# A change to a kernel

A Trainium2 kernel in raw Bass. Each change is traced through the code before it is run; then its result is given, and at the end why.

## The inputs

From the reference program:

~~~python
D_MODEL = 1024
BATCH = 1
SEQ = 512
DEPTH = 1
A_HEADS = 4
A_HEAD_DIM = 128
IDX_HEADS = 8
IDX_DIM = 64
TOPK_MAX = 256
B_HEADS = 4
B_KEY_DIM = 128
B_VAL_DIM = 128
B_CHUNK = 64
C_HEADS = 4
C_Q_RANK = 384
C_KV_RANK = 256
C_NOPE = 128
C_ROPE = 64
C_V = 128
ROPE_THETA = 10000.0
REL_BUCKETS = 32
REL_MAX_DIST = 128
D_FF = -(-8 * D_MODEL // (3 * 256)) * 256
QBLOCK = 128
EPS = 1e-6
N_BRANCH = 3
NEG_BIG = -1e30
LB_FLOOR = 1e-30
A_WIDTH = A_HEADS * A_HEAD_DIM
B_WIDTH = B_HEADS * B_VAL_DIM
C_WIDTH = C_HEADS * C_V
IN_SPLITS = (A_HEADS * A_HEAD_DIM, A_HEAD_DIM, A_HEAD_DIM,
             IDX_HEADS * IDX_DIM, IDX_DIM, IDX_HEADS,
             B_HEADS * B_KEY_DIM, B_HEADS * B_KEY_DIM,
             B_HEADS * B_VAL_DIM, B_HEADS * B_VAL_DIM,
             C_Q_RANK, C_KV_RANK, C_ROPE,
             N_BRANCH * D_MODEL)
IN_COLS = sum(IN_SPLITS)
ATTN_WIDTH = 512
N_HEADS = 8
HEAD_DIM = 64
N_KV_GROUPS = 2
HEADS_PER_GROUP = N_HEADS // N_KV_GROUPS
def setup_inputs(seed=0):
    out = dict(first_inputs(seed))
    for name, value in second_inputs(seed + 1).items():
        if name != "x":
            out[name + "_2"] = value
    return out
def setup_inputs(seed=0):
    import zlib
    import numpy as np
    out = dict(_drawn_inputs(seed))
    spreads = {}
    factors = {'mla_q_norm': 8.0,
     'mla_kv_norm': 8.0,
     'hgrn_out_norm': 8.0,
     'attn_norm': 4.16,
     'ffn_norm': 5.251,
     'final_norm': 2.828,
     'b_ada_2': 8.0,
     'norm_g_2': 8.0,
     'q_norm_g_2': 8.0,
     'k_cmp_norm_g_2': 8.0,
     'k_slc_norm_g_2': 8.0,
     'k_win_norm_g_2': 8.0,
     'cmp_pos_k_2': 8.0,
     'cmp_pos_v_2': 8.0,
     'cmp_w1_k_2': 5.345,
     'cmp_w2_k_2': 5.165,
     'ssm_a_re_2': 64.0,
     'ssm_a_im_2': 64.0,
     'ssm_log_dt_2': 64.0,
     'ssm_b_re_2': 64.0,
     'ssm_b_im_2': 64.0,
     'ssm_c_re_2': 64.0,
     'ssm_c_im_2': 64.0,
     'glu_w_2': 3.237,
     'glu_b_2': 180.244}
    for name, (base, spread) in spreads.items():
        noise = np.random.default_rng([zlib.crc32(name.encode()), seed]).standard_normal(out[name].shape)
        drawn = base * np.exp(spread * noise) if base else spread * noise
        out[name] = __import__('jax').numpy.asarray(drawn.astype(out[name].dtype))
    for name, factor in factors.items():
        out[name] = (out[name] * factor).astype(out[name].dtype)
    return out
~~~

## The kernel

This version passes the check below. Parts that the changes do not touch are left out, as marked.

~~~python
import itertools
import math
import numpy as np
import concourse.bass as bass
from concourse import mybir
F32 = mybir.dt.float32
I32 = mybir.dt.int32
BF16 = mybir.dt.bfloat16
F32R = mybir.dt.float32r
ALU = mybir.AluOpType
ACT = mybir.ActivationFunctionType
AX = mybir.AxisListType
P = 128
T = 512
NT = T // P
D = 1024
KD = D // P
# ... lines 18 to 22 left out
FF = 2816
NFF = FF // P
# ... lines 25 to 34 left out
TURN_CHUNKS = ("up_", "ff_", "dow", "wou")
# ... lines 36 to 115 left out
    at = {n: i for i, (n, _) in enumerate(plan())}
# ... lines 117 to 119 left out
    for tag, tiles in (("proj1", PROJ1), ("proj1b", PROJ1B)):
# ... lines 121 to 198 left out
    at, out = 0, {}
# ... lines 200 to 203 left out
class Tally:
    def __init__(self, known):
        self.count, self.known, self.named = {}, known, {}
    def up(self, sem, name=None, by=1):
        n = self.count[sem.name] = self.count.get(sem.name, 0) + by
        if name is not None:
            assert name not in self.named, name
            self.named[name] = n
        return n
    def at(self, name):
        return self.known[name] if self.known is not None else 1
def two_blocks_kernel(nc, wstream, ssm, xT, consts, small, pos_row, pos_col, pos_key, outT, known):
    tally = Tally(known)
    up, at = tally.up, tally.at
    base = {}
    def sb(name, cols, dt=F32):
        base[name] = -(-nc.sbuf_base // 32) * 32
        return nc.alloc_sbuf_tensor(name, [P, cols], dt)
    def rounded(name, cols):
        return nc.alloc_sbuf_tensor_at(f"{name}_r", [P, cols], F32R, offset=base[name])
# ... lines 224 to 226 left out
    tiles = sb("tiles", 22 * T)
    rows = sb("rows", 24 * P)
    wide = sb("wide", 5760)
    work = sb("work", 4608)
# ... lines 231 to 233 left out
    sml = sb("sml", sum(SMALL.values()))
    chosen = sb("chosen", NT * (NT + 1) // 2 * P, BF16)
    prow = sb("prow", T, I32)
    pcol = sb("pcol", NT, I32)
    pkey = sb("pkey", P, I32)
# ... lines 239 to 245 stand in the diff
    ROW = rows[:, 0:NT * 712].rearrange("p (n c) -> p n c", n=NT)
    coff, _ = offsets(CONST)
    soff, _ = offsets(SMALL)
    def con(name):
        a, b = coff[name]
# ... lines 251 to 256 left out
    S = [nc.alloc_psum_tensor(f"score{i}", [P, T], F32) for i in range(2)]
    U = [nc.alloc_psum_tensor(f"turn{i}", [P, T], F32) for i in range(2)]
    O = [nc.alloc_psum_tensor("sum0", [P, T], F32)]
    def part(t, a, n, **shape):
        v = t[:, a:a + n]
        return v.rearrange("p (k t) -> p k t", **shape) if shape else v
    REC_E = [part(work, 0, T), part(work, T, T)]
    REC_QK = [part(work, 2 * T, T), part(work, 3 * T, T)]
    REC_QX, REC_KX, REC_AT = part(work, 4 * T, T), part(work, 5 * T, T), part(work, 6 * T, T)
    REC_X = part(work, 7 * T, 6 * P)
# ... lines 267 to 273 left out
    CQT, CKVT = part(work, 0, 1536, k=3), part(work, 1536, 1024, k=2)
    QPET, KPET = part(work, 2560, 1024, k=2), part(work, 3584, T)
    BIAS = part(wide, 0, 5120, k=4)
    INDEX = [None] + [part(work, n * T, (n + 1) * P) for n in range(1, NT)]
    REL = [part(work, 6 * T + 8 * z, 8).bitcast(BF16) for z in range(3)]
    KEYSTEP = part(work, 6 * T + 64, P)
    def STEPS(g, cols):
        return part(work, 2 * T + g % 8 * P, P).bitcast(BF16)[:, 0:cols]
    BIAS_PARTS = [(0, (0, 1)), (0, (2, 3)), (1, (1, 2)), (1, (3,)), (2, (2, 3)), (3, (3,))]
    LOGITS = [part(work, 4 * T, T), part(work, 5 * T, T)]
    def upto(n):
# ... lines 285 to 291 stand in the diff
    GATE = [part(work, (6 + b) * T, T) for b in range(3)]
    SILU_C, MOD, GAIN2, POSB = stat[:, 192:200], stat[:, 200:224], stat[:, 224:232], stat[:, 232:240]
    R2 = part(wide, 0, NT * 1048, k=NT)
    KT2 = part(rows, 0, 4 * T, k=4)
    def HID(kv):
        return part(rows, 2048 + 128 * (kv == "v"), P, k=2)
    def HROW(kv):
        return part(work, 2 * T + 256 * (kv == "v"), 256)
    CB = part(work, 4 * T, 32 * 2 * NCMP, k=32)
    KC2, VCMP, KCT = part(rows, 2304, 256, k=2), part(rows, 2560, 128), part(rows, 2688, 64)
    CMP_P = part(probs, 0, 4 * NCMP)
    ATT = part(work, 0, 4 * T, k=NT)
    def K2(i):
        return part(work, 4 * T + i * T, T, k=NT)
    GB = [part(wide, 4712 + 32 * z, 32, k=NT) for z in range(3)]
    KCRAW = part(work, 0, P)
    GLUB = stat[:, 236:240]
    SSM_W = tiles[:, 14 * T:18 * T]
    BB = [SSM_W[:, 1024 * z:1024 * z + 512].rearrange("p (c n) -> p c n", c=4) for z in range(2)]
    CC = [SSM_W[:, 1024 * z + 512:1024 * z + 1024].rearrange("p (k t) -> p k t", k=16) for z in range(2)]
    def SSM(name, j=0):
        name = name + str(j % 2) if name in ("sr", "si", "sin", "cos", "br", "bi") else name
        i = ["t1", "t2", "wr", "wi", "sr0", "sr1", "si0", "si1", "turns", "sin0", "sin1", "cos0", "cos1",
             "br0", "br1", "bi0", "bi1"].index(name)
        return part(work, i * T, T) if i < 9 else part(rows, (i - 9) * T, T) if i < 15 else TL[:, i + 3, :]
    SC = {n: stat[:, 240 + 16 * i:256 + 16 * i] for i, n in enumerate(
# ... lines 318 to 322 left out
    gemm_full, gemm_done = sem("gemm_full"), sem("gemm_done")
    score_full, score_done = sem("score_full"), sem("score_done")
    turn_full, turn_done = sem("turn_full"), sem("turn_done")
    sum_full, sum_done = sem("sum_full"), sem("sum_done")
    steps_used = sem("steps_used")
    act_step, dve_step, pool_step = sem("act_step"), sem("dve_step"), sem("pool_step")
    ssm_in, stored = sem("ssm_in"), sem("stored")
    chunks = plan()
    chunk_at = {n: i for i, (n, _) in enumerate(chunks)}
# ... lines 332 to 337 stand in the diff
        def _(sp):
            sp.dma_start(cst[:, :], consts).then_inc(const_in, 16)
            sp.dma_start(sml[:, :], small).then_inc(small_in, 16)
            sp.dma_start(x_sb[:, :], xT).then_inc(x_in, 16)
            sp.dma_start(prow[:, :], pos_row).then_inc(small_in, 16)
            sp.dma_start(pcol[:, :], pos_col).then_inc(small_in, 16)
            sp.dma_start(pkey[:, :], pos_key).then_inc(small_in, 16)
            for i, (name, cols) in enumerate(chunks):
                if name == "proj2_0":
                    sp.wait_ge(turn_full, at("used down_7"))
# ... lines 348 to 354 stand in the diff
            sp.dma_start(outT, x_sb[:, :]).then_inc(stored, 16)
            sp.wait_ge(stored, 16)
        @block.tensor
        def _(pe):
            seen, sums = set(), [0]
            def have(name):
                if name not in seen:
                    seen.add(name)
                    i = chunk_at[name]
                    pe.wait_ge(slot_in[i % SLOTS], 16 * (i // SLOTS + 1))
                return chunk(name)
            def gemm_bank():
                n = tally.count.get("gemm_full", 0)
# ... lines 368 to 370 left out
            def score_bank():
                n = tally.count.get("score_full", 0)
# ... lines 373 to 375 left out
            def turn_bank():
                n = tally.count.get("turn_full", 0)
                if n >= 2:
                    pe.wait_ge(turn_done, n - 1)
                return U[n % 2]
            def sum_bank():
                n = sums[0]
                sums[0] += 1
                if n >= 1:
                    pe.wait_ge(sum_done, n)
                return O[0]
            def product(out, pairs):
# ... lines 388 to 398 stand in the diff
                return mm
            def feature_units(tag, tiles_, acts, to_turn=False):
                full = turn_full if to_turn else gemm_full
                for i, c in enumerate(by_threes(tiles_)):
                    w = have(f"{tag}_{i}").rearrange("p (c k n) -> p c k n", c=len(c), k=KD)
                    for e in range(len(c)):
                        b = turn_bank() if to_turn else gemm_bank()
                        mm = product(b[:, :], [(w[:, e, k, :], acts(k)) for k in range(KD)])
                        mm.then_inc(full, 1)
                        up(full)
                        if e == len(c) - 1:
                            tally.named[f"used {tag}_{i}"] = tally.count[full.name]
                        yield
            def row_units(chunk_name, cols, acts, kt=KD):
                w = have(chunk_name).rearrange("p (k n) -> p k n", k=kt)
                for n in range(NT):
                    b = gemm_bank()
                    mm = product(b[:, 0:cols], [(acts[:, k, n * P:(n + 1) * P], w[:, k, :]) for k in range(kt)])
                    mm.then_inc(gemm_full, 1)
                    up(gemm_full, f"full {chunk_name} {n}")
# ... lines 419 to 421 left out
            def feature_tiles(*a, **k):
                for _ in feature_units(*a, **k):
                    pass
# ... lines 425 to 427 left out
            def square_sums(name, src):
                pe.wait_ge(dve_step, at(f"squares {name}"))
                b = gemm_bank()
                product(b[:, :], [(ones, src[:, k, :]) for k in range(KD)]).then_inc(gemm_full, 1)
                up(gemm_full, f"full sums {name}")
            def turn(name, blocks, ready):
                b = turn_bank()
                pe.wait_ge(*ready)
                for src, r, dst in blocks:
                    mm = pe.transpose(b[0:src.shape[1], dst:dst + r], src, ident[0:r, 0:r])
                mm.then_inc(turn_full, 1)
                up(turn_full, f"full turn {name}")
            def attention(name, heads, query, key, value, width, before, turn_o=True):
                items = [(n, h) for n in range(NT) for h in range(heads)]
                last = len(items)
                for i in range(last + 3):
# ... lines 444 to 455 left out
                    if 1 <= i <= last:
# ... lines 457 to 462 left out
                        mm.then_inc(turn_full, 1)
                        up(turn_full, f"full {name} turn {i - 1}")
                    if 2 <= i <= last + 1:
# ... lines 466 to 468 left out
                        pe.wait_ge(turn_done, at(f"{name} probsT {i - 2}"))
# ... lines 470 to 480 left out
            def rows_out(name, cols, acts, w, kt, used):
                for n in range(NT):
                    b = gemm_bank()
                    product(b[:, 0:cols], [(acts(k)[:, n * P:(n + 1) * P], w(k)) for k in range(kt)]).then_inc(gemm_full, 1)
# ... lines 485 to 487 left out
            pe.wait_ge(dve_step, at("normed attn"))
            feature_tiles("proj1", PROJ1, lambda k: H[:, k, :])
            row_tiles("rows1_av", 200, H)
            pe.wait_ge(gemm_done, at("have ik"))
# ... lines 492 to 501 left out
            for h in range(4):
                q, k = TL[:, 9 + h, :], TL[:, h, :]
                pe.wait_ge(gemm_done, at("have bg"))
                pe.wait_ge(dve_step, at("keys rec"))
                def blocks(name, pairs, ready):
                    b = turn_bank()
                    pe.wait_ge(dve_step, at(ready))
                    for j, (l, r) in enumerate(pairs):
                        mm = pe.matmul(b[:, j * P:(j + 1) * P], l, r, start=True, stop=True)
                    mm.then_inc(turn_full, 1)
# ... lines 512 to 522 left out
                pe.wait_ge(turn_done, at(f"rec weights {h}"))
# ... lines 524 to 534 left out
            pe.wait_ge(turn_done, at("ckvT"))
            w = have("qb").rearrange("p (k n) -> p k n", k=3)
            for j in range(4):
                b = gemm_bank()
                product(b[:, :], [(w[:, k, j * P:(j + 1) * P], CQT[:, k, :]) for k in range(3)]).then_inc(gemm_full, 1)
# ... lines 540 to 543 left out
            for j in range(4):
                b = gemm_bank()
                product(b[:, :], [(w2[:, k, j * P:(j + 1) * P], CKVT[:, k, :]) for k in range(2)]).then_inc(gemm_full, 1)
# ... lines 547 to 552 left out
            pe.wait_ge(turn_done, at("qpeT"))
            pe.wait_ge(gemm_done, at("have vc"))
            def half(t, h):
                return t[64 * (h % 2):64 * (h % 2) + 64]
            attention("mla", 4, lambda h: [TL[:, 5 + h, :], half(QPET[:, h // 2, :], h)],
                      lambda h: [TL[:, h, :], half(KPET, h)],
                      lambda h, j: VC[:, j, h * P:(h + 1) * P], P, lambda n: None)
            pe.wait_ge(dve_step, at("increments"))
            for c_, (key, queries) in enumerate(BIAS_PARTS):
                banks = [turn_bank()]
                if len(queries) == 2:
                    n_ = tally.count["turn_full"] + 1
                    pe.wait_ge(turn_done, n_ - 1)
                    banks.append(U[n_ % 2])
                for g in range(32):
                    pe.wait_ge(dve_step, at(f"steps {c_} {g}"))
                    for e, b in enumerate(banks):
# ... lines 570 to 572 left out
                        if g == 31:
                            mm.then_inc(turn_full, 1)
                            up(turn_full)
                    if g < 31:
                        mm.then_inc(steps_used, 1)
                        up(steps_used, f"bias {c_} {g}")
# ... lines 579 to 589 stand in the diff
                if j == 0:
                    pe.wait_ge(turn_done, at("dsa oT 3"))
                for b_ in range(3):
                    b = turn_bank()
                    product(b[:, :], [(w[:, j % 2, b_, k, :], TL[:, branch[b_] + k, :]) for k in range(4)]).then_inc(turn_full, 1)
# ... lines 595 to 624 stand in the diff
                product(b[0:1, 0:384].rearrange("p (c n) -> p c n", c=3),
                        [(SILU_C[:, k:k + 1], w[:, :, k, :]) for k in range(KD)]).then_inc(gemm_full, 1)
                up(gemm_full, f"used ada_{i}")
            square_sums("final", H)
            for i in range(24):
                if i == 0:
                    b = turn_bank()
                    pe.wait_ge(gemm_done, at("have mod"))
                mm = pe.transpose(b[:, i:i + 1], MODROW[0:1, i * P:(i + 1) * P], ident[0:1, 0:1])
            mm.then_inc(turn_full, 1)
            up(turn_full)
            square_sums("block2", H)
            pe.wait_ge(dve_step, at("normed block2"))
            units = itertools.chain(feature_units("proj2", PROJ2, lambda k: H[:, k, :]), row_units("rows2_q0", 384, H),
                                    row_units("rows2_q1", 384, H), row_units("rows2_w", 280, H))
# ... lines 640 to 642 left out
            for j in range(17):
                if j < 16:
                    if j == 0:
                        pe.wait_ge(gemm_done, at("have u"))
                    r = slice(32 * (j % 4), 32 * (j % 4) + 32)
                    for z in range(2):
                        b = gemm_bank()
                        pe.matmul(b[:, :], BB[z][r, j // 4, :], TL[r, 2 + j // 4, :], start=True, stop=True)\
                            .then_inc(gemm_full, 1)
# ... lines 652 to 668 left out
            for j in range(4):
                b = gemm_bank()
                product(b[:, :], [(w[:, k, j * P:(j + 1) * P], TL[:, 2 + k, :]) for k in range(4)]).then_inc(gemm_full, 1)
                up(gemm_full)
            tally.named["used glu"] = tally.count["gemm_full"]
            pe.wait_ge(gemm_done, at("have zs"))
            for kv, tile in (("k", 0), ("v", 1)):
# ... lines 676 to 679 left out
                product(b[0:2 * NCMP, 0:256], [(CB[:, lo + l, :], w[:, l, :]) for w, lo, n in parts for l in range(n)])\
                    .then_inc(gemm_full, 1)
# ... lines 682 to 687 left out
            for kv in "kv":
                b = gemm_bank()
                pe.wait_ge(turn_done, at(f"hidden T {kv}"))
# ... lines 691 to 693 left out
                mm.then_inc(gemm_full, 1)
# ... lines 695 to 702 left out
            pe.wait_ge(turn_done, at("kT 3"))
# ... lines 704 to 713 left out
            for i in range(8):
# ... lines 715 to 720 left out
                mm.then_inc(turn_full, 1)
# ... lines 722 to 724 left out
                pe.wait_ge(turn_done, at(f"cmp probsT {i}"))
# ... lines 726 to 741 left out
            pe.wait_ge(turn_done, at("attn T 3"))
            feature_tiles("wout2", range(8), lambda k: TL[:, 6 + k, :], to_turn=True)
        @block.scalar
        def _(act):
            def step(ins, name=None, sem_=act_step):
                n = up(sem_, name)
                ins.then_inc(sem_, 1)
                act.wait_ge(sem_, n)
            drained = [0]
            def drain(fills, out, name=None, func=ACT.Identity, bias=0.0, scale=1.0, cols=T, rows_=P, src=None):
                n = drained[0]
                drained[0] += 1
                act.wait_ge(gemm_full, n + 1)
                b = G[n % 3][0:rows_, 0:cols] if src is None else src(G[n % 3])
                step(act.activation(out, b, func, bias=bias, scale=scale), name, gemm_done)
            def attention_exp(name, heads, logits=None):
                for i in range(NT * heads):
# ... lines 759 to 761 left out
                    if i >= 2:
                        act.wait_ge(turn_full, at(f"full {name} turn {i - 2}"))
                    if h == 0 and n >= 2:
                        act.wait_ge(sum_done, at(f"{name} o {n - 2}"))
                    src = S[(at(f"full {name} score {i}") - 1) % 2][:, 0:cols] if logits is None else logits(i, cols)
                    step(act.activation(probs[:, i % 2 * T:i % 2 * T + cols], src, ACT.Exp,
# ... lines 768 to 777 stand in the diff
            act.wait_ge(const_in, 16)
            act.wait_ge(small_in, 64)
            sums_out("attn")
            dest = {"iq": 0, "ik": 4, "bf": 5, "bq": 9, "aq": 13, "ak": 17, "bg": 18}
            scales = {"bq": P ** -0.5, "aq": P ** -0.5, "bg": 0.5}
            def project(tiles_, names=()):
                for n, i in tiles_:
                    drain(1, TL[:, dest[n] + i, :], f"tile {n} {i}", scale=scales.get(n, 1.0))
            project(PROJ1)
            for n in range(NT):
                drain(1, ROW[:, n, 0:200], "have ik" if n == NT - 1 else None, cols=200)
            for i in range(24):
                n = 1 + i // 8
                act.wait_ge(score_full, at(f"full index {i}"))
                if i >= 2:
                    act.wait_ge(dve_step, at(f"index added {i - 2}"))
                step(act.activation(probs[:, i % 2 * T:i % 2 * T + (n + 1) * P], S[i % 2][:, 0:(n + 1) * P], ACT.Relu),
                     f"index relu {i}", score_done)
# ... lines 796 to 798 left out
            for n in range(NT):
                k = drained[0]
                drained[0] += 1
                act.wait_ge(gemm_full, k + 1)
                step(act.activation(ROW[:, n, 584:712], G[k % 3][:, 0:128], ACT.Identity))
                step(act.activation(CKV[:, n, :], G[k % 3][:, 128:384], ACT.Identity), None, gemm_done)
            for n in range(NT):
                drain(1, CQ[:, n, :], "have bg" if n == NT - 1 else None, cols=384)
# ... lines 807 to 819 left out
            step(act.activation(w0, tiles[:, 18 * T:22 * T], ACT.Tanh), "rec gate")
            for h in range(4):
                bt = TL[:, 5 + h, :]
# ... lines 823 to 828 left out
            for j in range(4):
                drain(1, TL[:, 5 + j, :], scale=MLA_SCALE)
            for n in range(NT):
                drain(1, QPE[:, n, :], "have qpe" if n == NT - 1 else None, scale=MLA_SCALE, cols=256)
            for j in range(4):
                drain(1, TL[:, j, :])
            for n in range(NT):
                drain(1, VC[:, n, :], "have vc" if n == NT - 1 else None)
            act.wait_ge(dve_step, at("angles"))
            step(act.activation(trig[:, P:2 * P], trig[:, 0:P], ACT.Sin))
            step(act.activation(trig[:, 0:P], trig[:, 0:P], ACT.Abs))
# ... lines 840 to 858 stand in the diff
                k = drained[0]
                drained[0] += 1
                act.wait_ge(gemm_full, k + 1)
# ... lines 862 to 870 stand in the diff
            sums_out("block2")
            scale2 = {"za": 0.5, "zs": 0.25}
            dest2 = {"kcr": 0, "vcr": 1, "u": 2, "za": 6, "zs": 10}
            def drains2():
                for n, i in PROJ2:
                    drain(1, TL[:, dest2[n] + i, :], f"have {n}" if i == 3 else f"have {n} {i}", scale=scale2.get(n, 1.0))
                    yield
                for a_, c_ in ((0, 384), (384, 384), (768, 280)):
                    for n in range(NT):
                        drain(1, R2[:, n, a_:a_ + c_], "have rows2" if (a_, n) == (768, NT - 1) else None, cols=c_)
# ... lines 881 to 907 left out
            for j in range(4):
                drain(1, part(work, (4 + j) * T, T), f"glu {j}", func=ACT.Tanh, scale=0.5, bias=GLUB[:, j:j + 1])
            act.wait_ge(dve_step, at("ssm out"))
            for kv in "kv":
                drain(1, HROW(kv)[0:2 * NCMP, :], f"hidden {kv}", func=ACT.Gelu_apprx_tanh, cols=256, rows_=2 * NCMP)
            drain(1, KCRAW[0:NCMP, :], "have kc", cols=P, rows_=NCMP)
            drain(1, VCMP[0:NCMP, :], "have vcmp", cols=P, rows_=NCMP)
# ... lines 915 to 917 left out
            for i in range(8):
                n, e = divmod(i, 2)
                act.wait_ge(score_full, at(f"full cmp {i}"))
                if i >= 1:
                    act.wait_ge(turn_done, at(f"cmp probsT {i - 1}"))
                step(act.activation(CMP_P, S[(at(f"full cmp {i}") - 1) % 2][:, 0:4 * NCMP], ACT.Identity),
# ... lines 924 to 930 left out
            step(act.activation(w2t, tiles[:, 6 * T:10 * T], ACT.Tanh), "tanh za")
        @block.vector
        def _(dve):
            def step(ins, name=None, sem_=dve_step):
                n = up(sem_, name)
                ins.then_inc(sem_, 1)
                dve.wait_ge(sem_, n)
            turned = [0]
# ... lines 939 to 944 stand in the diff
                dve.wait_ge(act_step, at(f"root {name}"))
                step(dve.reciprocal(y, y))
                step(dve.tensor_tensor(z, y, y, ALU.mult))
                step(dve.tensor_tensor(z, z, a, ALU.mult))
                step(dve.tensor_scalar(z, z, -0.5, 1.5, ALU.mult, ALU.add))
                step(dve.tensor_tensor(y, y, z, ALU.mult), f"rstd {name}")
                for k in range(KD):
# ... lines 952 to 955 left out
                    if heads is not None and k >= 2:
                        split(f"{name} {k - 2}", out[:, k - 2, :], heads[:, k - 2, :], H_REST[:, k - 2, :])
                if heads is not None:
                    for k in (KD - 2, KD - 1):
                        split(f"{name} {k}", out[:, k, :], heads[:, k, :], H_REST[:, k, :])
# ... lines 961 to 968 left out
            def take_turn(name, dst, scalar=None, cols=T, rows_=P, view=None, eng=None):
                n = turned[0]
                turned[0] += 1
                dve.wait_ge(turn_full, n + 1)
                src = U[n % 2][0:rows_, 0:cols]
                if view is not None:
                    src = view(src)
# ... lines 976 to 980 left out
            def attention_max(name, heads, finish, take_o=None, logits=None):
                items = [(n, h) for n in range(NT) for h in range(heads)]
                last = len(items)
                for i in range(last + 3):
                    if i < last:
# ... lines 986 to 988 left out
                        src = S[(at(f"full {name} score {i}") - 1) % 2][:, 0:cols]
                        if i >= 2:
                            dve.wait_ge(score_done, at(f"{name} probs {i - 2}"))
                        if logits is not None:
                            src = logits(i, n, h, src)
# ... lines 994 to 1017 left out
            def probs_over_sums(name, dst, heads, gate=None):
                def finish(n):
                    last = (n + 1) * heads - 1
                    dve.wait_ge(score_done, at(f"{name} probs {last}"))
# ... lines 1022 to 1025 left out
                    dve.wait_ge(sum_full, at(f"{name} summed {last}"))
# ... lines 1027 to 1029 left out
                    if gate is None:
                        if n:
                            dve.wait_ge(turn_full, at(f"full turn {name} o {n - 1}"))
# ... lines 1033 to 1049 left out
            for i in range(24):
                n, h = 1 + i // 8, i % 8
                r, iw = probs[:, i % 2 * T:i % 2 * T + (n + 1) * P], ROW[:, n, 128 + h:129 + h]
                dve.wait_ge(score_done, at(f"index relu {i}"))
# ... lines 1054 to 1067 left out
            dve.wait_ge(gemm_done, at("have bg"))
# ... lines 1069 to 1083 left out
            for h in range(4):
# ... lines 1085 to 1097 left out
                def take_level(l):
                    m = turned[0]
                    turned[0] += 1
                    dve.wait_ge(turn_full, m + 1)
# ... lines 1102 to 1138 left out
            for n in range(NT):
                m = turned[0]
                turned[0] += 1
                dve.wait_ge(turn_full, m + 1)
# ... lines 1143 to 1175 left out
            dve.wait_ge(gemm_done, at("have qpe"))
# ... lines 1177 to 1188 left out
            inc, rest = stat[:, 64:80], stat[:, 80:96]
            tt(inc, sm("rel"), sm("rel_before"), ALU.subtract)
            for z in range(3):
                step(dve.tensor_copy(REL[z], inc), "increments" if z == 2 else None)
                step(dve.tensor_copy(rest, REL[z]))
                tt(inc, inc, rest, ALU.subtract)
            ts(KEYSTEP, pkey[:, :], con("least"), None, ALU.add)
            for c_, (key, queries) in enumerate(BIAS_PARTS):
# ... lines 1197 to 1202 left out
                for n in queries:
                    m = turned[0]
                    turned[0] += 1
                    dve.wait_ge(turn_full, m + 1)
                    lo = upto(n) + key * P
                    step(dve.tensor_tensor(BIAS[:, :, lo:lo + P], U[m % 2][:, :].rearrange("p (s h) -> p h s", h=4),
                                           chosen[:, lo:lo + P].unsqueeze(1).broadcast_to([P, 4, P]), ALU.add), None, turn_done)
            def biased(i, n, h, src):
                out = LOGITS[i % 2][:, 0:(n + 1) * P]
                tt(out, src, BIAS[:, h, upto(n):upto(n + 1)], ALU.add)
# ... lines 1213 to 1218 stand in the diff
                    dve.wait_ge(gemm_done, at(f"gate {j} {b_}"))
                    m = turned[0]
                    turned[0] += 1
                    dve.wait_ge(turn_full, m + 1)
                    stt(m1 if b_ else m0, GATE[b_], 1.0, U[m % 2][:, :], ALU.add, ALU.mult, None, turn_done)
                    if b_ == 1:
# ... lines 1225 to 1245 stand in the diff
                dve.wait_ge(gemm_done, at(f"ff gate {j}"))
                stt(a, a, 1.0, hb, ALU.add, ALU.mult)
                m = turned[0]
                turned[0] += 1
                dve.wait_ge(turn_full, m + 1)
# ... lines 1251 to 1259 stand in the diff
            m = turned[0]
            turned[0] += 1
            dve.wait_ge(turn_full, m + 1)
            step(dve.tensor_tensor(MOD, U[m % 2][:, 0:24], sm("b_ada"), ALU.add), None, turn_done)
            stt(GAIN2, MOD[:, 8:16], 1.0, sm("g_2"), ALU.add, ALU.mult)
            rms_scale("block2", lambda k: GAIN2[:, k:k + 1], H, shift=lambda k: MOD[:, k:k + 1])
# ... lines 1266 to 1318 left out
            for j in range(16):
# ... lines 1320 to 1324 left out
                t1, t2, wr, wi, br, bi_, sr, si = [SSM(n, j) for n in ("t1", "t2", "wr", "wi", "br", "bi", "sr", "si")]
# ... lines 1326 to 1353 left out
            dve.wait_ge(gemm_done, at("have zs"))
            step(dve.memset(CB, 0.0))
            for i, kv in enumerate("kv"):
                if i:
                    dve.wait_ge(gemm_done, at("hidden k"))
                pos = sm(f"pos_{kv}")
                for g in range(2):
                    r = slice(64 * g, 64 * g + 64)
                    src = TL[r, i, :].rearrange("p (n l) -> p l n", l=16)
# ... lines 1363 to 1368 left out
            dve.wait_ge(gemm_done, at("have vcmp"))
# ... lines 1370 to 1381 left out
            dve.wait_ge(gemm_done, at("have rows2"))
# ... lines 1383 to 1451 left out
            for n in range(NT):
                m = turned[0]
                turned[0] += 1
                dve.wait_ge(turn_full, m + 1)
# ... lines 1456 to 1462 left out
            def step(ins, name=None):
                n = up(pool_step, name)
                ins.then_inc(pool_step, 1)
                pool.wait_ge(pool_step, n)
# ... lines 1467 to 1503 left out
~~~

## The check

Each version is built for the chip and then run in the instruction-level simulator with its race detector on. The run must end, and the outputs must be finite and agree with the reference within bounds. A version can fail by a data race, a semaphore race, a deadlock, NaN or inf, wrong values, a read of memory that it has not written, or a refusal by the build. The simulator fills memory that was never written with NaN and refuses most reads of bytes that still belong to an earlier tile.

## Change 1, to the kernel above

~~~diff
--- before.py
+++ after.py
@@ -239,7 +239,7 @@
     stat = sb("stat", 512)
     trig = sb("trig", 2 * NT * 32)
     ring_r, h_r, wide_r = rounded("ring", SLOTS * CHUNK), rounded("h_sb", KD * T), rounded("wide", 5760)
-    rows_r, work_r = rounded("rows", 24 * P), rounded("work", 4608)
+    rows_r, work_r, tiles_r = rounded("rows", 24 * P), rounded("work", 4608), rounded("tiles", 22 * T)
     X = x_sb[:, :].rearrange("p (k t) -> p k t", k=KD)
     H = h_sb[:, :].rearrange("p (k t) -> p k t", k=KD)
     TL = tiles[:, :].rearrange("p (k t) -> p k t", k=22)
@@ -285,7 +285,19 @@
         return n * (n + 1) // 2 * P
     H_HEAD = part(wide_r, 0, KD * T, k=KD)
     H_REST = h_r[:, :].rearrange("p (k t) -> p k t", k=KD)
-    FF_HEAD = [part(rows_r, 0, 2 * KD * P), part(work_r, 4 * T, 2 * KD * P)]
+    HEADS = [[part(rows_r, z * KD * P, KD * P) for z in range(3)],
+             [part(wide_r, 8 * T, KD * P), part(work_r, 4 * T, KD * P), part(work_r, 2 * T, KD * P)]]
+    HIDDEN_HEAD = [part(work_r, (6 + z) * T, T) for z in range(3)] + [part(wide_r, 10 * T, T)]
+    HIDDEN_HEAD += [H_HEAD[:, k, :] for k in range(KD)] + [H_REST[:, k, :] for k in range(KD)]
+    HIDDEN_HEAD += [part(work_r, z * T, T) for z in range(2)]
+    TL_REST = tiles_r[:, :].rearrange("p (k t) -> p k t", k=22)
+    SPLIT = [f"gate_{j}" for j in range(8)] + [f"wout_{i}" for i in range(3)] + [f"ff_{j}" for j in range(NFF)] + \
+            [f"down_{j}" for j in range(8)]
+    def head_of(name, q, n=1):
+        return HEADS[(SPLIT.index(name) + 1) % 2][q // KD][:, q % KD * P:(q % KD + n) * P]
+    def parts_of(name):
+        cols = chunks[chunk_at[name]][1]
+        return [(z, c, min(KD * P, cols - c)) for z, c in enumerate(range(0, cols, KD * P))]
     SIDE = [2, 1, 1] * 5 + [2]
     MODROW = rows
     MIX = [0, 1, 2, 3, 4, 18, 19, 20]
@@ -332,6 +344,8 @@
     def chunk(name, t=ring):
         i = chunk_at[name]
         return t[:, (i % SLOTS) * CHUNK:(i % SLOTS) * CHUNK + chunks[i][1]]
+    def used(name):
+        return turn_full if name[:3] in TURN_CHUNKS else gemm_full, at(f"used {name}")
     block = nc.Block()
     with block:
         @block.sync
@@ -348,7 +362,7 @@
                     sp.dma_start(SSM_W, ssm).then_inc(ssm_in, 16)
                 if i >= SLOTS:
                     last = chunks[i - SLOTS][0]
-                    sp.wait_ge(turn_full if last[:3] in TURN_CHUNKS else gemm_full, at(f"used {last}"))
+                    sp.wait_ge(*used(last))
                 sp.dma_start(ring[:, (i % SLOTS) * CHUNK:(i % SLOTS) * CHUNK + cols],
                              wstream[i, :, 0:cols]).then_inc(slot_in[i % SLOTS], 16)
             sp.wait_ge(dve_step, at("out ready"))
@@ -388,11 +402,15 @@
                 for i, (l, r) in enumerate(pairs):
                     mm = pe.matmul(out, l, r, start=(i == 0), stop=(i == len(pairs) - 1))
                 return mm
-            def split_product(out, weights, acts, ready=()):
-                last = len(weights) - 1
-                for k, ((wh, wr), (ah, ar)) in enumerate(zip(weights, acts)):
+            def split_product(out, name, q0, acts, ready=None):
+                last = len(acts) - 1
+                for k, (ah, ar) in enumerate(acts):
+                    q = q0 + k
+                    if q % KD == 0:
+                        pe.wait_ge(dve_step, at(f"split {name} {q // KD}"))
                     if ready:
                         pe.wait_ge(dve_step, at(ready[k]))
+                    wh, wr = head_of(name, q), chunk(name, ring_r)[:, q * P:(q + 1) * P]
                     pe.matmul(out, wh, ah, start=(k == 0), stop=False)
                     pe.matmul(out, wh, ar, start=False, stop=False)
                     mm = pe.matmul(out, wr, ah, start=False, stop=(k == last))
@@ -579,11 +597,12 @@
             attention("dsa", 4, lambda h: [TL[:, 13 + h, :]], lambda h: [TL[:, 17, :]],
                       lambda h, j: ROW[:, j, 0:128], P, lambda n: None)
             branch = {0: 13, 1: 9, 2: 5}
+            acts = [(H_HEAD[:, k, :], H_REST[:, k, :]) for k in range(KD)]
             for j in range(8):
-                w = have(f"gate_{j}").rearrange("p (b k n) -> p b k n", b=3, k=KD)
                 for b_ in range(3):
                     b = gemm_bank()
-                    product(b[:, :], [(w[:, b_, k, :], H[:, k, :]) for k in range(KD)]).then_inc(gemm_full, 1)
+                    split_product(b[:, :], f"gate_{j}", b_ * KD, acts,
+                                  None if j or b_ else [f"split attn {k}" for k in range(KD)]).then_inc(gemm_full, 1)
                     up(gemm_full)
                 tally.named[f"used gate_{j}"] = tally.count["gemm_full"]
                 w = have(f"up_{j // 2}").rearrange("p (e b k n) -> p e b k n", e=2, b=3, k=4)
@@ -595,30 +614,32 @@
                     up(turn_full)
                 if j % 2:
                     tally.named[f"used up_{j // 2}"] = tally.count["turn_full"]
-            pe.wait_ge(dve_step, at("mixed"))
-            feature_tiles("wout", range(8), lambda k: TL[:, MIX[k], :], to_turn=True)
+            mixed = [(H_HEAD[:, k, :], TL_REST[:, MIX[k], :]) for k in range(KD)]
+            for j in range(8):
+                b = turn_bank()
+                split_product(b[:, :], f"wout_{j // 3}", j % 3 * KD, mixed,
+                              None if j else [f"split mixed {k}" for k in range(KD)]).then_inc(turn_full, 1)
+                up(turn_full)
+                if j % 3 == 2 or j == 7:
+                    tally.named[f"used wout_{j // 3}"] = tally.count["turn_full"]
             square_sums("ffn", H)
-            acts = [(H_HEAD[:, k, :], H_REST[:, k, :]) for k in range(KD)]
             for j in range(NFF):
-                pe.wait_ge(dve_step, at(f"split ff_{j}"))
-                head = FF_HEAD[j % 2].rearrange("p (b k n) -> p b k n", b=2, k=KD)
-                rest = chunk(f"ff_{j}", ring_r).rearrange("p (b k n) -> p b k n", b=2, k=KD)
                 b = gemm_bank()
-                split_product(b[:, :], [(head[:, 0, k, :], rest[:, 0, k, :]) for k in range(KD)], acts,
-                              () if j else [f"split ffn {k}" for k in range(KD)]).then_inc(gemm_full, 1)
+                split_product(b[:, :], f"ff_{j}", 0, acts,
+                              None if j else [f"split ffn {k}" for k in range(KD)]).then_inc(gemm_full, 1)
                 up(gemm_full)
                 b = turn_bank()
-                split_product(b[:, :], [(head[:, 1, k, :], rest[:, 1, k, :]) for k in range(KD)], acts).then_inc(turn_full, 1)
+                split_product(b[:, :], f"ff_{j}", KD, acts).then_inc(turn_full, 1)
                 up(turn_full)
                 tally.named[f"used ff_{j}"] = tally.count["turn_full"]
-            pe.wait_ge(dve_step, at("silu c"))
-            pe.wait_ge(turn_done, at("ff hidden"))
+            hidden = [(HIDDEN_HEAD[k], TL_REST[:, k, :]) for k in range(NFF)]
             for j in range(8):
-                w = have(f"down_{j}").rearrange("p (k n) -> p k n", k=NFF)
                 b = turn_bank()
-                product(b[:, :], [(w[:, k, :], TL[:, k, :]) for k in range(NFF)]).then_inc(turn_full, 1)
+                split_product(b[:, :], f"down_{j}", 0, hidden,
+                              None if j else [f"split hidden {k}" for k in range(NFF)]).then_inc(turn_full, 1)
                 up(turn_full)
                 tally.named[f"used down_{j}"] = tally.count["turn_full"]
+            pe.wait_ge(dve_step, at("silu c"))
             for i in range(8):
                 b = gemm_bank()
                 w = have(f"ada_{i}").rearrange("p (c k n) -> p c k n", c=3, k=KD)
@@ -768,10 +789,16 @@
                                         bias=stat[:, 8 + i % 2:9 + i % 2], scale=1.0,
                                         accum_out=stat[:, 16 + (n % 2) * 8 + h:17 + (n % 2) * 8 + h]),
                          f"{name} probs {i}", score_done)
-            def weights_head(name, dst):
-                i = chunk_at[name]
+            def weights_head(name):
+                i, n = chunk_at[name], SPLIT.index(name)
                 act.wait_ge(slot_in[i % SLOTS], 16 * (i // SLOTS + 1))
-                step(act.activation(dst, chunk(name), ACT.Identity), f"head {name}")
+                if n >= 2:
+                    act.wait_ge(*used(SPLIT[n - 2]))
+                for z, c, cols in parts_of(name):
+                    step(act.activation(head_of(name, z * KD, cols // P), chunk(name)[:, c:c + cols], ACT.Identity),
+                         f"head {name} {z}")
+            def head(name, dst, src):
+                step(act.activation(dst, src, ACT.Identity), f"head {name}")
             def sums_out(name):
                 drain(1, work[:, 0:T], f"mean {name}", bias=con("misc")[:, 1:2], scale=1.0 / D)
                 step(act.activation(work[:, T:2 * T], work[:, 0:T], ACT.Sqrt), f"root {name}")
@@ -840,19 +867,29 @@
             step(act.activation(trig[:, 0:P], trig[:, 0:P], ACT.Sin, bias=con("misc")[:, 2:3], scale=-1.0), "trig")
             attention_exp("mla", 4)
             attention_exp("dsa", 4, lambda i, cols: LOGITS[i % 2][:, 0:cols])
+            act.wait_ge(dve_step, at("dsa done"))
+            for k in range(KD):
+                head(f"attn {k}", H_HEAD[:, k, :], H[:, k, :])
+                if k == 1:
+                    weights_head("gate_0")
+            weights_head("gate_1")
             for j in range(8):
                 for b_ in range(3):
-                    if j >= 1 or b_ == 0:
-                        act.wait_ge(dve_step, at(f"mixed {j - 1}") if j else at("dsa done"))
+                    if j >= 1:
+                        act.wait_ge(dve_step, at(f"mixed {j - 1}"))
                     drain(1, GATE[b_], f"gate {j} {b_}", func=ACT.Tanh, scale=0.5)
+                if j < 7:
+                    weights_head(SPLIT[j + 2])
+            for k in range(KD):
+                act.wait_ge(dve_step, at(f"mixed {k}"))
+                head(f"mixed {k}", H_HEAD[:, k, :], TL[:, MIX[k], :])
             step(act.activation(SILU_C, sm("c2"), ACT.Tanh, scale=0.5), "tanh c")
-            act.wait_ge(dve_step, at("mixed"))
-            for j in range(2):
-                weights_head(f"ff_{j}", FF_HEAD[j])
+            for name in ("wout_1", "wout_2", "ff_0", "ff_1"):
+                weights_head(name)
             sums_out("ffn")
             for k in range(KD):
                 act.wait_ge(dve_step, at(f"normed ffn {k}"))
-                step(act.activation(H_HEAD[:, k, :], H[:, k, :], ACT.Identity), f"head ffn {k}")
+                head(f"ffn {k}", H_HEAD[:, k, :], H[:, k, :])
             for j in range(NFF):
                 if j >= 2:
                     act.wait_ge(turn_done, at(f"ff {j - 2}"))
@@ -862,9 +899,16 @@
                 step(act.activation(part(work, j % 2 * T, T), G[k % 3][:, :], ACT.Tanh, scale=0.5))
                 step(act.activation(part(work, (2 + j % 2) * T, T), G[k % 3][:, :], ACT.Identity, scale=0.5),
                      f"ff gate {j}", gemm_done)
-                if j + 2 < NFF:
-                    act.wait_ge(turn_full, at(f"used ff_{j}"))
-                    weights_head(f"ff_{j + 2}", FF_HEAD[j % 2])
+                if j + 1 < NFF:
+                    weights_head(SPLIT[SPLIT.index(f"ff_{j}") + 2])
+                if 2 <= j < 6:
+                    head(f"hidden {j - 2}", HIDDEN_HEAD[j - 2], TL[:, j - 2, :])
+            act.wait_ge(*used(f"ff_{NFF - 1}"))
+            for k in range(4, NFF):
+                act.wait_ge(turn_done, at(f"ff {k}"))
+                head(f"hidden {k}", HIDDEN_HEAD[k], TL[:, k, :])
+            for j in range(1, 8):
+                weights_head(f"down_{j}")
             for i in range(8):
                 drain(1, MODROW[0:1, 384 * i:384 * i + 384], "have mod" if i == 7 else None, cols=384, rows_=1)
             sums_out("final")
@@ -939,6 +983,11 @@
             def split(name, x, head, rest):
                 dve.wait_ge(act_step, at(f"head {name}"))
                 tt(rest, x, head.bitcast(F32), ALU.subtract, f"split {name}")
+            def weights_split(name, only=(0, 1, 2)):
+                for z, c, cols in parts_of(name):
+                    if z in only:
+                        split(f"{name} {z}", chunk(name)[:, c:c + cols], head_of(name, z * KD, cols // P),
+                              chunk(name, ring_r)[:, c:c + cols])
             def rms_scale(name, gain, out, source=X, shift=None, heads=None):
                 a, y, z = work[:, 0:T], work[:, T:2 * T], work[:, 2 * T:3 * T]
                 dve.wait_ge(gemm_done, at(f"mean {name}"))
@@ -1213,6 +1262,12 @@
                 return out
             attention_max("dsa", 4, probs_over_sums("dsa", lambda n: work[:, 0:T], 4), o_to_tiles("dsa", 13), biased)
             step(dve.memset(stat[:, 60:61], 0.0), "dsa done")
+            for k in range(KD):
+                split(f"attn {k}", H[:, k, :], H_HEAD[:, k, :], H_REST[:, k, :])
+                if k == 1:
+                    weights_split("gate_0", (0,))
+            weights_split("gate_0", (1, 2))
+            weights_split("gate_1")
             for j in range(8):
                 m0, m1 = part(work, 0, T), part(work, T, T)
                 for b_ in range(3):
@@ -1225,21 +1280,25 @@
                         tt(m0, m0, m1, ALU.add)
                     if b_ == 2:
                         tt(TL[:, MIX[j], :], m0, m1, ALU.add, f"mixed {j}")
-            step(dve.memset(stat[:, 60:61], 0.0), "mixed")
-            def add_to_x(scalar):
+                if j < 7:
+                    weights_split(SPLIT[j + 2])
+            for k in range(KD):
+                split(f"mixed {k}", TL[:, MIX[k], :], H_HEAD[:, k, :], TL_REST[:, MIX[k], :])
+            weights_split("wout_1")
+            def add_to_x(scalar, after=None):
                 for j in range(8):
                     m = turned[0]
                     turned[0] += 1
                     dve.wait_ge(turn_full, m + 1)
                     stt(X[:, j, :], U[m % 2][:, :], scalar(j), X[:, j, :], ALU.mult, ALU.add, None, turn_done)
+                    if after and j in after:
+                        weights_split(after[j])
             dve.wait_ge(act_step, at("tanh c"))
             stt(SILU_C, SILU_C, 1.0, sm("c2"), ALU.add, ALU.mult)
             ts(GLUB, sm("glu_b"), 0.5, None, ALU.mult)
             ts(SILU_C, SILU_C, 0.5, None, ALU.mult, name="silu c")
-            add_to_x(lambda j: 0.5)
+            add_to_x(lambda j: 0.5, {2: "wout_2", 5: "ff_0", 7: "ff_1"})
             squares("ffn")
-            for j in range(2):
-                split(f"ff_{j}", chunk(f"ff_{j}"), FF_HEAD[j], chunk(f"ff_{j}", ring_r))
             rms_scale("ffn", lambda k: sm("g_ffn")[:, k:k + 1], H, heads=H_HEAD)
             for j in range(NFF):
                 a, hb = part(work, j % 2 * T, T), part(work, (2 + j % 2) * T, T)
@@ -1251,9 +1310,14 @@
                 step(dve.tensor_tensor(TL[:, j, :], a, U[m % 2][:, :], ALU.mult), f"ff {j}", turn_done)
                 if j == NFF - 1:
                     tally.named["ff hidden"] = tally.named[f"ff {j}"]
-                if j + 2 < NFF:
-                    split(f"ff_{j + 2}", chunk(f"ff_{j + 2}"), FF_HEAD[j % 2], chunk(f"ff_{j + 2}", ring_r))
-            add_to_x(lambda j: 1.0)
+                if j + 1 < NFF:
+                    weights_split(SPLIT[SPLIT.index(f"ff_{j}") + 2])
+                if 3 <= j < 7:
+                    split(f"hidden {j - 3}", TL[:, j - 3, :], HIDDEN_HEAD[j - 3], TL_REST[:, j - 3, :])
+            for k in range(4, NFF):
+                split(f"hidden {k}", TL[:, k, :], HIDDEN_HEAD[k], TL_REST[:, k, :])
+            weights_split("down_1")
+            add_to_x(lambda j: 1.0, {j: f"down_{j + 2}" for j in range(6)})
             squares("final")
             rms_scale("final", lambda k: sm("g_final")[:, k:k + 1], X)
             squares("block2")
~~~

### Trace

1. Hunks in order.
 - `tiles_r` aliases `tiles` as F32R.
 - `FF_HEAD` becomes `HEADS` (two sets of three 1024-column parts). `HIDDEN_HEAD`, `TL_REST`, `SPLIT`, `head_of` and `parts_of` are new.
 - `used(name)` picks turn_full or gemm_full; SP calls it.
 - `split_product` waits once per weight part and takes its operands by name.
 - PE: gate, wout, ff and down use it. The waits on "mixed" and "ff hidden" go, and "silu c" moves below down.
 - ScalarE: `weights_head` writes parts after `used(SPLIT[n-2])`. Heads are added for attn, mixed, hidden and down.
 - VectorE: `weights_split`, with splits of attn, gate, mixed, wout, ff, hidden and down.

2. Extents. Set 0 is rows 0..3072, and rows holds 24*128 = 3072. Set 1 is wide 4096..5120, work 2048..3072 and work 1024..2048. `HIDDEN_HEAD` is work 3072..4608 (3), wide 5120..5632 (1), H_HEAD wide 0..4096 (8), H_REST (8) and work 0..1024 (2). That makes 22 = NFF. wide ends at 5760 and work at 4608. Nothing leaves its tensor. `tiles_r` is an alias and adds no bytes.

3. Indices into weights. Gate is laid out (b k n), so q = b_*8+k. wout is (c k n), so q = (j%3)*8+k; j=7 gives c=1, q=8..15 of wout_2, whose two tiles make 2048 columns. ff uses q0 = 0 and 8. down has 2816 columns, in parts of 1024, 1024 and 768; q = 0, 8, 16 wait for splits 0, 1, 2, and q=21 ends at column 768 of the third part. Every part that a product reads has its wait.

4. Parity. gate_0 is index 0, set 1; gate_1 is set 0; gate_7 (7) set 0; wout_0 (8) set 1; wout_1 set 0; wout_2 (10) set 1; ff_0 (11) set 0; ff_1 (12) set 1; down_0 (33) set 0; down_1 (34) set 1; down_7 (40) set 1. Reuse of a set waits for `used(SPLIT[n - 2])`, the last product that read it.

5. Do the first heads overwrite dsa data? ScalarE waits for "dsa done", which VectorE raises after `attention_max`, including the sum_full waits. BIAS (wide), LOGITS (work 4T, 5T) and ROW (rows) are finished by then. gate_0 and gate_1 have no n-2 wait and need none. The oT 3 turn keeps its own wait before the up products.

6. Gate loop. Scratch is m0, m1 at work 0..1024 and GATE at work 3072..4608, while set 1 lies at 1024..3072: disjoint. At j=0 ScalarE drains three banks, then heads gate_2 after used gate_0 (three gate products). VectorE splits it after "mixed 0". At j=1 PE needs split gate_1, made before the loop. At j=6 the pair is wout_0; at j=7 none.
 Startup: ScalarE order is attn 0, attn 1, gate_0 (all parts), attn 2..7, gate_1. VectorE order is attn 0, 1, gate_0 part 0, attn 2..7, parts 1, 2, gate_1. Each head precedes its split without a cycle.

7. Can the ring starve such a lookahead? `SLOTS` and `plan()` are left out. Taking the order PE consumes (g0 u0 g1 g2 u1 g3), three slots would suffice: g2 needs g0 used; g3 at j=1 needs g1 used, and u1 before it needs u0, used by PE's up at j=1, whose banks VectorE drains in the same trip before waiting on head gate_3. PE no longer calls `have` for these chunks; the slot_in wait is on ScalarE, then head, then split, then PE. That chain orders the DMA before the product, and `used` orders the next DMA behind it. The in-place remainder is written before PE's wait passes.

8. Mixed. H_HEAD is rewritten by `head mixed k`; is PE still reading it for gate_7? ScalarE has drained gate 7 b_=2 by then, so gemm_full covers all three products, and the Trainium skill's TensorE page says matmuls complete in program order. TL[MIX[k]] is written by `mixed k`, read for its head, then rewritten by the split in place; PE waits for `split mixed k` at j=0. Since PE makes all eight of these waits at j=0, j>0 needs no further wait for mixed.

9. wout. ScalarE: wout_1 (used gate_7), wout_2 (used wout_0), ff_0 (used wout_1), ff_1 (used wout_2). VectorE: split wout_1, turns 0..2, split wout_2, turns 3..5, split ff_0, turns 6, 7, split ff_1. PE's j=2 needs turn 0 released, j=5 needs turn 3, j=7 needs turn 5: all released before VectorE waits on the corresponding head. "tanh c" precedes head wout_1. No cycle.

10. `rms_scale` scratch z is work 1024..1536, inside set 1's third part. Live heads then are ff_0 in rows and ff_1 in wide 4096 and work 2048, two parts only. Third part empty. The wout_0 products that read it ended before turn 2 was taken.

11. ff loop. Scratch is work 0..2048; ff_1-type heads sit from work 2048 up, hidden 0..2 from 3072. At j=0, `SPLIT[13]` is ff_2 after used ff_0. At j=10 it is ff_12. At j=20 it is index 33, down_0, after used ff_20; j=21 none. Hidden 0 is headed at ScalarE j=2 after turn_done ff 0 and split at VectorE j=3; hidden 3 at j=5 and j=6. TL 0..3 are not written again by ff.

12. After the loop ScalarE waits for used ff_21 before H_HEAD and H_REST receive hidden 4..19. Hidden 20 goes to work 0, where a of j=20 lived: the wait "ff 20" covers it. down_1's third part lies in the hb scratch at work 1024..2048, headed after "ff 21". No overwrite of live data.

13. down. VectorE splits 4..21, down_1, then turns; after turn j it splits down_{j+2}, whose head waits for used down_j, a product already taken. PE j=0 waits for splits 0..21 individually, replacing "ff hidden". Then MODROW in rows: its drain follows an ada matmul behind down_7 on PE, so set 0 readers are finished. SSM_W's DMA still waits for used down_7, which follows the splits of TL 14..17. `squares("final")` follows turn 7, which follows every read of hidden heads in H.

14. Operand types. Both matmul operands are F32R, written by ScalarE or VectorE with F32R output; subtraction reads `head.bitcast(F32)`. Three products per tile, start only at k=0, stop on the last `wr, ah`. Names such as `head gate_0 0` do not collide in the printed lines. Values lose only rest times rest.

15. Weighing: no printed line fails. The riskiest access is the hidden heads placed over H_HEAD, H_REST and work scratch, closed by `act.wait_ge(*used(f"ff_{NFF - 1}"))` and `act.wait_ge(turn_done, at(f"ff {k}"))`. What remains open is the unseen ring depth and the omitted Pool lines. The forecast is a pass.

Verdict before the run: it passes the check (chance of passing: 84 in 100).

### Result

The version passed the check.

## Why change 1 passed

A near version deadlocked:

~~~text
DeadlockException: Deadlock detected!
simulate(): machine quiescent with 11 timeline(s) still parked — deadlock:
  Core 0: ACT waits for PE, PE waits for DVE, DVE waits for ACT.
  Core 0: ACT is stuck at I-7744 (Activation, kernel.py:798): turn_full (Sem111) is 128 and must be >= 129. PE I-3494 (Matmult, kernel.py:416) would add 1, but comes 24 instructions after I-3470, where PE is stuck; 135 more instructions would add to it.
[cut]
~~~

From that version to this one:

~~~diff
--- before.py
+++ after.py
@@ -884,7 +884,7 @@
                 act.wait_ge(dve_step, at(f"mixed {k}"))
                 head(f"mixed {k}", H_HEAD[:, k, :], TL[:, MIX[k], :])
+            step(act.activation(SILU_C, sm("c2"), ACT.Tanh, scale=0.5), "tanh c")
             for name in ("wout_1", "wout_2", "ff_0", "ff_1"):
                 weights_head(name)
-            step(act.activation(SILU_C, sm("c2"), ACT.Tanh, scale=0.5), "tanh c")
             sums_out("ffn")
             for k in range(KD):
~~~

The easiest place to break is the hand-over from the gates to `wout`. VectorE makes `weights_split("wout_1")`, then stands at `dve.wait_ge(act_step, at("tanh c"))`, and only afterwards releases turn banks in `add_to_x`. This version issues "tanh c" on ScalarE before `for name in ("wout_1", "wout_2", "ff_0", "ff_1")`, so VectorE gets past that wait whatever head `wout_2` and the heads after it wait for.

The near version issues it after those heads. Head `wout_2` has index 10 and waits for `used(SPLIT[8])`, that is `wout_0`, whose use is counted at the third turn product (j=2). `turn_bank` lets that product start only when product 0's bank is released, by VectorE's first turn in `add_to_x`. VectorE waits for "tanh c", which stands behind head `wout_2`.

The message fits: ACT is stuck on `turn_full` at 128, needing 129, and PE's increment comes 24 instructions after I-3470, which is the 8 times 3 matmuls of one `split_product`. Counted from the hunk headers, line 798 is the activation in `weights_head` and line 416 is the last matmul of a triple in `split_product`. The message names neither the chunk nor PE's wait; that they are head `wout_2` and the bank wait follows from the order of the printed code. The rule comes from the code: a queue's later instruction cannot release its own earlier wait.

On a chip. No chip run of this version is shown, and a pass in the simulator leaves that open.

The trace in hindsight. The forecast was right. Step 9 decided it: it lists the `wout` heads with their `used` waits, the turns released before each split, and ""tanh c" precedes head wout_1", which is the exact order that the near version breaks. Recounted, product j needs turn j-2, so products 2, 5 and 7 need turns 0, 3 and 5.

Step 7 rested on left-out lines, since `SLOTS` and the body of `plan()` are not printed; step 15 left the ring depth and the Pool lines open. The pass settles these for the simulator only. Step 15 named the hidden heads as the riskiest access; their closing lines are real, but the near run shows the "tanh c" order as the tighter place.

To carry over. When a change puts `used` waits into an engine's queue ahead of an older small step, check who waits for that step: if the waiter is also the engine that frees the banks behind the `used` count, and it waits for the step before it frees them, the step must be issued before the new waits, or the waiter must free the banks first.
